# Stick-breaking attention: scores, softplus and suffix sums repacked from four PSUM banks into three, with the suffix sums done as high/low float32r matmuls

A Trainium2 kernel in raw Bass, reviewed for correctness before it was run.

## The reference

~~~python
import jax, jax.numpy as jnp
from jax import lax
import numpy as np
D_MODEL = 2048
BATCH = 1
SEQ = 256
DEPTH = 2
N_A_LAYERS = DEPTH // 2
N_B_LAYERS = DEPTH - N_A_LAYERS
POOL_WINDOWS = (2, 4, 8, 16)
N_POOL_GROUPS = len(POOL_WINDOWS)
POOL_GROUP_DIM = D_MODEL // N_POOL_GROUPS
HEAD_DIM = 128
N_HEADS = D_MODEL // HEAD_DIM
Q_BLOCK = 128
N_GROUPS = 4
EXPERTS_PER_GROUP = 4
N_EXPERTS = N_GROUPS * EXPERTS_PER_GROUP
TOP_K_IN_GROUP = 2
D_FF_EXPERT = D_MODEL // 4
EPS = 1e-6
kernel_name = "hybrid_pool_stickbreak_hmoe"
def rmsnorm(x, g):
    xf = x.astype(jnp.float32)
    y = xf * lax.rsqrt(jnp.mean(xf * xf, axis=-1, keepdims=True) + EPS)
    return (y * g.astype(jnp.float32)).astype(x.dtype)
def pool_mixer(x, pool_w, pool_scale):
    B, S, D = x.shape
    xf = x.reshape(B, S, N_POOL_GROUPS, POOL_GROUP_DIM).astype(jnp.float32)
    csum = jnp.cumsum(xf, axis=1)
    pos = jnp.arange(S)
    outs = []
    for gi, w in enumerate(POOL_WINDOWS):
        c = csum[:, :, gi]
        c_prev = jnp.pad(c, ((0, 0), (w, 0), (0, 0)))[:, :S]
        cnt = jnp.minimum(pos + 1, w).astype(jnp.float32)[None, :, None]
        outs.append((c - c_prev) / cnt - xf[:, :, gi])
    pooled = jnp.stack(outs, axis=2).astype(x.dtype)
    y = jnp.einsum("bsgc,gcd->bsgd", pooled, pool_w).reshape(B, S, D)
    return y * pool_scale
def head_rms(x, g):
    xf = x.astype(jnp.float32)
    y = xf * lax.rsqrt(jnp.mean(xf * xf, axis=-1, keepdims=True) + EPS)
    return (y * g.astype(jnp.float32)).astype(x.dtype)
def shared_kv(h, kv_norm, w_kv, k_norm):
    B, S, D = h.shape
    kv = rmsnorm(h, kv_norm) @ w_kv
    k, v = jnp.split(kv, 2, axis=-1)
    k = head_rms(k.reshape(B, S, N_HEADS, HEAD_DIM), k_norm)
    v = v.reshape(B, S, N_HEADS, HEAD_DIM)
    return k.transpose(0, 2, 1, 3), v.transpose(0, 2, 1, 3)
def stick_breaking(q, k, v):
    S = q.shape[2]
    scale = HEAD_DIM ** -0.5
    outs = []
    for b0 in range(0, S, Q_BLOCK):
        n_k = b0 + Q_BLOCK
        qb = q[:, :, b0:n_k]
        kb = k[:, :, :n_k]
        vb = v[:, :, :n_k]
        z = jnp.einsum("bhqd,bhkd->bhqk", qb, kb).astype(jnp.float32) * scale
        t_pos = b0 + jnp.arange(Q_BLOCK)
        s_pos = jnp.arange(n_k)
        causal = s_pos[None, :] < t_pos[:, None]
        log_keep = jnp.where(causal, jax.nn.log_sigmoid(-z), 0.0)
        after = lax.cumsum(log_keep, axis=3, reverse=True) - log_keep
        a = jnp.where(causal, jnp.exp(jax.nn.log_sigmoid(z) + after), 0.0)
        outs.append(jnp.einsum("bhqk,bhkd->bhqd", a.astype(vb.dtype), vb))
    return jnp.concatenate(outs, axis=2)
def stick_breaking_layer(x, k, v, w_q, q_norm, w_o):
    B, S, D = x.shape
    q = head_rms((x @ w_q).reshape(B, S, N_HEADS, HEAD_DIM), q_norm)
    o = stick_breaking(q.transpose(0, 2, 1, 3), k, v)
    return o.transpose(0, 2, 1, 3).reshape(B, S, D) @ w_o
def hier_moe(x, w_grp, b_grp, w_rt, b_rt, w_gate, w_up, w_down):
    B, S, D = x.shape
    T = B * S
    xt = x.reshape(T, D)
    grp_logits = (xt @ w_grp + b_grp).astype(jnp.float32)
    grp_prob = jax.nn.softmax(grp_logits, axis=-1)
    g_idx = jnp.argmax(grp_logits, axis=-1)
    g_w = jnp.take_along_axis(grp_prob, g_idx[:, None], axis=-1)
    exp_logits = (jnp.einsum("td,gde->tge", xt, w_rt) + b_rt).astype(jnp.float32)
    sel = jnp.take_along_axis(exp_logits, g_idx[:, None, None], axis=1)[:, 0]
    top_v, top_i = lax.top_k(sel, TOP_K_IN_GROUP)
    top_w = jax.nn.softmax(top_v, axis=-1) * g_w
    within = jnp.sum(jax.nn.one_hot(top_i, EXPERTS_PER_GROUP, dtype=jnp.float32)
                     * top_w[..., None], axis=1)
    gate = (jax.nn.one_hot(g_idx, N_GROUPS, dtype=jnp.float32)[:, :, None]
            * within[:, None, :]).reshape(T, N_EXPERTS).astype(x.dtype)
    h = jax.nn.silu(jnp.einsum("td,edf->tef", xt, w_gate)) * jnp.einsum("td,edf->tef", xt, w_up)
    y = jnp.einsum("tef,efd->td", h * gate[:, :, None], w_down)
    return y.reshape(B, S, D)
def setup_inputs(seed: int = 0) -> dict:
    key = jax.random.key(seed)
    ks = jax.random.split(key, 20)
    f32 = jnp.float32
    D, C, HD, F = D_MODEL, POOL_GROUP_DIM, HEAD_DIM, D_FF_EXPERT
    def nrm(k, shape, fan_in):
        return jax.random.normal(k, shape, f32) * fan_in ** -0.5
    def gain(k, shape):
        return 1.0 + 0.05 * jax.random.normal(k, shape, f32)
    return {
        "x": jax.random.normal(ks[0], (BATCH, SEQ, D), f32),
        "norm_mix": gain(ks[1], (DEPTH, D)),
        "norm_ffn": gain(ks[2], (DEPTH, D)),
        "pool_w": nrm(ks[3], (N_A_LAYERS, N_POOL_GROUPS, C, C), C),
        "pool_scale": gain(ks[4], (N_A_LAYERS, D)),
        "kv_norm": gain(ks[5], (D,)),
        "w_kv": nrm(ks[6], (D, 2 * D), D),
        "k_norm": gain(ks[7], (HD,)),
        "w_q": nrm(ks[8], (N_B_LAYERS, D, D), D),
        "q_norm": gain(ks[9], (N_B_LAYERS, HD)),
        "w_o": nrm(ks[10], (N_B_LAYERS, D, D), D),
        "moe_w_grp": nrm(ks[11], (DEPTH, D, N_GROUPS), D),
        "moe_b_grp": 0.01 * jax.random.normal(ks[12], (DEPTH, N_GROUPS), f32),
        "moe_w_rt": nrm(ks[13], (DEPTH, N_GROUPS, D, EXPERTS_PER_GROUP), D),
        "moe_b_rt": 0.01 * jax.random.normal(ks[14], (DEPTH, N_GROUPS, EXPERTS_PER_GROUP), f32),
        "moe_w_gate": nrm(ks[15], (DEPTH, N_EXPERTS, D, F), D),
        "moe_w_up": nrm(ks[16], (DEPTH, N_EXPERTS, D, F), D),
        "moe_w_down": nrm(ks[17], (DEPTH, N_EXPERTS, F, D), F),
    }
def reference(x, norm_mix, norm_ffn, pool_w, pool_scale, kv_norm, w_kv, k_norm,
              w_q, q_norm, w_o, moe_w_grp, moe_b_grp, moe_w_rt, moe_b_rt,
              moe_w_gate, moe_w_up, moe_w_down):
    h = x
    k = v = None
    for i in range(DEPTH):
        if i < N_A_LAYERS:
            h = h + pool_mixer(rmsnorm(h, norm_mix[i]), pool_w[i], pool_scale[i])
        else:
            j = i - N_A_LAYERS
            if j == 0:
                k, v = shared_kv(h, kv_norm, w_kv, k_norm)
            h = h + stick_breaking_layer(rmsnorm(h, norm_mix[i]), k, v,
                                         w_q[j], q_norm[j], w_o[j])
        h = h + hier_moe(rmsnorm(h, norm_ffn[i]), moe_w_grp[i], moe_b_grp[i],
                         moe_w_rt[i], moe_b_rt[i], moe_w_gate[i], moe_w_up[i],
                         moe_w_down[i])
    return h
_drawn_inputs = setup_inputs
def setup_inputs(seed=0):
    import zlib
    import numpy as np
    out = dict(_drawn_inputs(seed))
    spreads = {}
    factors = {'k_norm': 3.891, 'q_norm': 3.918, 'moe_b_grp': 5.177, 'moe_b_rt': 4.401}
    for name, (base, spread) in spreads.items():
        noise = np.random.default_rng([zlib.crc32(name.encode()), seed]).standard_normal(out[name].shape)
        drawn = base * np.exp(spread * noise) if base else spread * noise
        out[name] = __import__('jax').numpy.asarray(drawn.astype(out[name].dtype))
    for name, factor in factors.items():
        out[name] = (out[name] * factor).astype(out[name].dtype)
    return out
~~~

## The kernel before

This version passed the check below.

Parts that the change does not touch are left out, as marked.

~~~python
from contextlib import ExitStack
import numpy as np
import concourse.bass as bass
from concourse import mybir
F32 = mybir.dt.float32
BF16 = mybir.dt.bfloat16
I32 = mybir.dt.int32
ALU = mybir.AluOpType
ACT = mybir.ActivationFunctionType
AX_X = mybir.AxisListType.X
P = 128
SEQ = 256
D = 2048
NT = SEQ // P
KD = D // P
NG = 4
GD = D // NG
WINDOWS = (2, 4, 8, 16)
HD = 128
NH = D // HD
HG = NH // NG
EXP = 16
EPG = EXP // NG
FF = 512
KF = FF // P
CAP = 64
NPAIR = EXP // 2
NBLK = 4
BLK = D // NBLK
SLOTS = 12
PAIR_SLOTS = 2 * SLOTS
EXTRA = 5
EARLY = 2
WIDE = SLOTS + EXTRA
PEELED = 3
AHEAD = PEELED * PAIR_SLOTS
FIRST = WIDE + EARLY
EARLY_LOADS = (6, 7)
ROUND = [m for m in range(FIRST) if m not in EARLY_LOADS]
BEFORE = {m: m - WIDE if m - FIRST >= WIDE else ROUND[m - FIRST] for m in range(FIRST, AHEAD)}
# ... lines 41 to 44 left out
PLACES = {m: place_of(m) for m in range(AHEAD)}
EXTRA_USES = [sum(1 for m in range(AHEAD) if PLACES[m] == ("extra", j)) for j in range(EXTRA)] + [1] * EARLY
def use_of(m):
    return 1 + use_of(BEFORE[m]) if m in BEFORE else 0
OLD_XR = 18
ISSUE_ORDER = [[0, 1, 2, 3, 4, 5, 8, 9, 10, 11, 12, *EARLY_LOADS, 13, 14, 15, 16, 17, OLD_XR],
               [OLD_XR, 0, 1, 2, 3, 4, 5, 8, 9, 10, 11, 12, *EARLY_LOADS, 13, 14, 15, 16, 17]]
MOE_SLOTS = NPAIR * PAIR_SLOTS - sum(EXTRA_USES)
UNIT_BUFS = 3
EPS = 1e-6
BIG = 1e30
F32R = mybir.dt.float32r
ZC = SEQ + P
C_ID, C_TRI, C_IOTA = 0, 128, 256
C_TIE = C_IOTA + CAP
C_STACK = C_TIE + 16
C_EARLY = C_STACK + 20
C_NSUF, C_NONE, C_ADD = C_EARLY, C_EARLY + 128, C_EARLY + 256
C_END = C_ADD + ZC
REACH = 16
BAND = P + REACH + P
V_MIX, V_Q, V_KV, V_FFN, V_HEAD, V_END = 0, 16, 32, 48, 80, 82
def constant_table():
    c = np.zeros((P, C_END), np.float32)
    row, col = np.arange(P)[:, None], np.arange(P)[None, :]
    c[:, C_ID:C_ID + P] = row == col
    c[:, C_TRI:C_TRI + P] = row < col
    c[:, C_NSUF:C_NSUF + P] = -(row >= col).astype(np.float32)
    c[:, C_NONE:C_NONE + P] = -1.0
# ... lines 74 to 83 left out
        m = ((src <= dst) & (src > dst - w)) / np.minimum(dst + 1, w) - (src == dst)
        out[:, g, :P + REACH], out[:, g, P + REACH:] = m[:P, :P + REACH], m[P:, P:]
    return out.reshape(P, NG * BAND)
def build(nc, x, norm_mix, norm_ffn, pool_w, pool_scale, kv_norm, w_kv, k_norm, w_q, q_norm, w_o,
          w_grp, b_grp, w_rt, b_rt, w_gate, w_up, w_down, table, bands, out):
    with ExitStack() as ctx:
        def sb(name, shape, dt=F32):
            return ctx.enter_context(nc.sbuf_tensor(name, shape, dt))
        def sem(name):
            return ctx.enter_context(nc.semaphore(name))
        ring = sb("ring", [P, SLOTS, 2048])
        resid = sb("resid", [P, NT, D])
        const = sb("const", [P, C_END])
        vecs = sb("vecs", [P, V_END])
        ffn_gain = sb("ffn_gain", [P, 2, KD])
        bias = sb("bias", [P, 2, 20])
        w_route = sb("w_route", [P, 2 * KD * 20 + 12])
        ssq_part = sb("ssq_part", [P, NT, NBLK])
        ssq = sb("ssq", [P, NT])
        rs = sb("rs", [P, NT])
        rs_rest = sb("rs_rest", [P, NT])
        rs_parts = sb("rs_parts", [P, NT, 3], BF16)
        slot_scale = sb("slot_scale", [CAP, 2, 2])
        half = sb("half", [P, NT * HG])
        head_ssq = sb("head_ssq", [P, NT, HG])
        head_rs = sb("head_rs", [P, NT, HG])
# ... lines 110 to 114 left out
        KB = 1024
        ARENA = -(-nc.sbuf_base // 32) * 32
        sb("arena", [P, 102 * KB // 4])
        def at(offset, name, shape, dt=F32):
            return nc.alloc_sbuf_tensor_at(name, shape, dt, offset=ARENA + offset)
        xs = at(0, "xs", [P, 2, KD, SEQ], F32R)
# ... lines 121 to 131 left out
        scale_3 = at(90 * KB, "scale_3", [P, BLK])
        scale_rows = [scale_012[:, 0, :], scale_012[:, 1, :], scale_012[:, 2, :], scale_3[:, :]]
        xr = at(56 * KB, "xr", [P, 8, SEQ])
        xr_all = at(56 * KB, "xr_all", [P, KD, SEQ])
        parts = at(72 * KB, "parts", [P, 3, NT, D], BF16)
        rest = at(96 * KB, "rest", [P, NT, BLK])
        junk = at(100 * KB, "junk", [P, BLK], BF16)
        oT = at(56 * KB, "oT", [P, NH, SEQ])
        kT = at(72 * KB, "kT", [P, HG, SEQ])
        qT = at(76 * KB, "qT", [P, HG, SEQ])
        vrow = at(80 * KB, "vrow", [P, NT, HG * HD])
        raw = at(84 * KB, "raw", [P, NT, HG, HD])
        lnk = at(88 * KB, "lnk", [P, HG, ZC])
        soft = at(94 * KB, "soft", [P, HG, ZC])
        att = soft
        squares = at(100 * KB, "squares", [P, HG, HD])
        junk_att = at(88 * KB, "junk_att", [P, D])
        y_hi = at(0, "y_hi", [P, NBLK, BLK], F32R)
        xg = at(8 * KB, "xg", [P, 2, KD, CAP])
        silu_g = at(16 * KB, "silu_g", [CAP, FF])
        hid = at(18 * KB, "hid", [CAP, FF])
        hidT = at(20 * KB, "hidT", [P, 2, KF, CAP])
        pick = at(31 * KB, "pick", [P, NT, 2, CAP], BF16)
        logitsT = at(24 * KB, "logitsT", [P, SEQ])
        putT = at(25 * KB, "putT", [P, SEQ], F32R)
        lg = at(26 * KB, "lg", [P, NT, 20])
# ... lines 158 to 184 left out
        ps = ctx.enter_context(nc.psum_tensor("ps", [P, 8, 512], F32))
# ... lines 186 to 189 left out
        FIRST_SCALES = ps[0:CAP, 5, 506:512]
# ... lines 191 to 247 left out
                for l in range(2)]
        proj_out = sem("proj_out")
        sq_done = sem("sq_done")
        head_sums = sem("head_sums")
        head_rs_done = sem("head_rs_done")
        head_normed = sem("head_normed")
        heads_turned = sem("heads_turned")
        heads_out = sem("heads_out")
        z_done = sem("z_done")
        act_step = sem("act_step")
        ln_done = sem("ln_done")
        soft_done = sem("soft_done")
        cum_done = sem("cum_done")
        shift_done = sem("shift_done")
        att_done = sem("att_done")
        o_done = sem("o_done")
        o_out = sem("o_out")
        stored = sem("stored")
        START_MOE = [NG, NG + MOE_SLOTS + NG * SLOTS + NBLK * 4]
        START_ATT = START_MOE[0] + MOE_SLOTS
        START_O = START_ATT + NG * SLOTS
        UNIT_ATT = 2 * NG
        UNIT_O = UNIT_ATT + 2 * NG * SLOTS
        ADD_BASE = [8, 16 + 8 * NPAIR]
        ADD_O = 8 + 8 * NPAIR
        TURN_ROUTE = [8, 24]
        TURN_ATT = 16
        TILE0_ATT = NG
        TILE0_O = NG + 3 * NG
        SSQ = [2, 2 + 8, 2 + 8 + 2, 2 + 8 + 2 + 8]
        TABLES = 16 * 6
        ROUTES = 16 * 6
        VECS, IDENT, W_ROUTE, GAINS, BIASES = 1, 2, 4, 5, 6
# ... lines 281 to 286 left out
        RING_OF = {}
        EXTRA_OF = {}
# ... lines 289 to 294 left out
        LOAD_OF = {r: m for m, r in RING_OF.items()}
# ... lines 296 to 307 left out
        WIDE_FROM = 4
# ... lines 309 to 327 left out
        WARM_START, WARM_BANDS, WARM_ROUTE, WARM_PICK, WARM_UNITS = 56, 16, 16, 6, 4
        BAND_BANKS = (0, 1, 2, 3, 0, 1, 6, 7)
        TURN_AT = 11
        WS_EXTRA = 3
        EXTRA_BUFS = [extra[:, j, :] for j in (1, 2, 0, 3, 4)] + [early[j][:, :] for j in range(EARLY)]
        LAST_UNITS = (UNIT_ATT, UNIT_O + 8 * NBLK)
        XS_HALF_READ = (4, UNIT_O + 8 * (NBLK - 1) + 4)
        def last_use(l, b):
            return max(u for u in range(LAST_UNITS[l]) if u % UNIT_BUFS == b) + 1
        MIX_BANKS = (4, 2)
        PUT_BANKS = ((4, 5), (2, 3), (4, 5), (6, 7))
        X_BANKS = (2, 3, 0, 1, 2, 3, 6, 7)
        LAST_DOWN = (16, 20)
        HALF = BLK // 2
        LAST = EXP - 1
        def last_y_ps(c, h):
            return ps[CAP * h:CAP * h + CAP, 1, 0:HALF] if c % 2 == 0 else ps[CAP * h:CAP * h + CAP, 0, HALF:2 * HALF]
        def in_tiles(s, t, c):
            half = parts[:, s, t, c // 2 * 1024:(c // 2 + 1) * 1024].rearrange("q (j p) -> q j p", j=8)
            return half[:, :, 64 * (c % 2):64 * (c % 2) + 64]
        def rest_tiles(t):
            return rest[:, t].rearrange("q (j p) -> q j p", j=8)
        def resid_tiles(t, c):
            return resid[:, t, c * BLK:(c + 1) * BLK].rearrange("q (p j) -> q j p", j=8)
        def resid_top(t, c):
            return resid[:, t, c * BLK:(c + 1) * BLK].bitcast(BF16).rearrange("q (p j h) -> q j p h", j=8, h=2)[:, :, :, 1]
        def rest_top(t):
            return rest[:, t].bitcast(BF16).rearrange("q (j p h) -> q j p h", j=8, h=2)[:, :, :, 1]
        block = ctx.enter_context(nc.Block())
        @block.sync
        def _(sp):
            def load(n, src, dst=None, i=0, per=0):
                if n >= SLOTS:
                    before, value = when_read(n - SLOTS)
                    sp.wait_ge(before, value + i * per * (2 if before is unit_lo else 1))
                sp.dma_start(four(n) if dst is None else dst, src).then_inc(slot_loaded[n % SLOTS], 16)
            def expert_load(l, e, m):
                if m < 8:
# ... lines 366 to 376 left out
            def moe(l):
                n0 = START_MOE[l]
                for m in ISSUE_ORDER[l] + list(range(FIRST, AHEAD)):
                    e, part = m // SLOTS, m % SLOTS
                    if m in EXTRA_OF:
# ... lines 382 to 395 left out
                        sp.dma_start(row.rearrange("p (k c) -> p k c", k=4) if part < 8 else row,
                                     expert_load(l, e, part)).then_inc(extra_loaded[j], 16)
                    else:
                        n = n0 + RING_OF[m]
# ... lines 400 to 443 left out
            sp.dma_start(vec_rows[V_MIX:V_Q + KD, :], norm_mix.rearrange("l (k p) -> (l k) p", p=P)).then_inc(table_loaded, 16)
            sp.dma_start(const[:, 0:C_EARLY], table[:, 0:C_EARLY]).then_inc(table_loaded, 16)
            sp.dma_start(vec_rows[V_KV:V_KV + KD, :], kv_norm.rearrange("(k p) -> k p", p=P)).then_inc(table_loaded, 16)
            sp.dma_start(vec_rows[V_FFN:V_FFN + 2 * KD, :], norm_ffn.rearrange("l (k p) -> (l k) p", p=P)).then_inc(table_loaded, 16)
# ... lines 448 to 465 left out
            group(0, START_ATT, 0)
            sp.dma_start(const[:, C_EARLY:C_END], table[:, C_EARLY:C_END]).then_inc(late_loaded, 16)
            with sp.Fori(1, NG) as g:
                group(g, START_ATT + SLOTS, g - 1)
# ... lines 470 to 531 left out
        def _(act):
# ... lines 533 to 569 left out
            def second(l, c, t):
                act.wait_ge(rest_done[t], NBLK * l + c + 1)
                nc.scalar.activation(in_tiles(1, t, c), rest_top(t), ACT.Copy).then_inc(mid_done[t], 1)
            def moe(l, between=None):
                n0 = NPAIR * PAIR_SLOTS * l
# ... lines 575 to 579 left out
                def expert_in(i, b):
# ... lines 581 to 585 left out
                    nc.scalar.activation(hidT[:, b], ps[:, 1 - b, 0:KF * CAP].rearrange("p (k s) -> p k s", k=KF),
                                         ACT.Copy).then_inc(hidT_done, 1)
                def y_out(b, c, y):
                    h = c % 2
                    nc.scalar.activation(y[CAP * b:CAP * b + CAP, c, :], ps[CAP * h:CAP * h + CAP, 2 + c // 2, :],
                                         ACT.Copy).then_inc(y_hi_done, 1)
                def pair(i):
                    for b in range(2):
                        expert_in(i, b)
                        if b == 0:
                            nc.scalar.activation(putT[:, :], ps[:, 1, SEQ:2 * SEQ], ACT.Copy).then_inc(putT_done, 1)
                        act.wait_ge(slot_read, n0 + SLOTS * (2 * i + b + 1))
                        for c in range(NBLK):
# ... lines 599 to 601 left out
                def last_pairs(between=None):
                    pair(NPAIR - 2)
                    for b in range(2):
# ... lines 605 to 609 left out
                        nc.scalar.activation(hidT[:, b], ps[:, 0, 0:KF * CAP].rearrange("p (k s) -> p k s", k=KF),
                                             ACT.Copy).then_inc(hidT_done, 1)
                        if b == 0:
                            nc.scalar.activation(last_putT[:, :], ps[:, 0, SEQ:2 * SEQ], ACT.Copy).then_inc(putT_done, 1)
                    act.wait_ge(slot_read, n0 + SLOTS * (LAST - 1) + LAST_DOWN[1])
                    for c in range(NBLK):
                        y_out(0, c, last_y_hi)
                    def last_y(c):
                        act.wait_ge(slot_read, n0 + SLOTS * LAST + 8 + c + 1)
                        for h in range(2):
                            nc.scalar.activation(last_y_hi[CAP:2 * CAP, c, h * HALF:(h + 1) * HALF],
                                                 last_y_ps(c, h), ACT.Copy).then_inc(y_hi_done, 1)
                    for c in range(NBLK):
                        last_y(c)
                    if between is not None:
                        between()
                    act.wait_ge(mix_done, 8 * NPAIR * (l + 1) - 1)
                    nc.scalar.activation(resid[:, 0, 3 * BLK:], ps[:, PUT_BANKS[3][0], :], ACT.Copy).then_inc(row0_added, 1)
                act.wait_ge(route_dve, 3 * (l + 1))
                count = act.value_load(flags[0:1, l:l + 1], min_val=0, max_val=SEQ)
                with act.If(count > CAP):
                    last_pairs()
                    with act.Fori(0, EXP) as e:
                        for t in range(NT):
# ... lines 634 to 637 left out
                            nc.scalar.activation(o_hidT[:, :, :], ps[:, 2, :].rearrange("p (k s) -> p k s", k=KF),
                                                 ACT.Copy).then_inc(over[l]["hidT"], 1)
                    act.wait_ge(over[l]["added"], 4 * NT * EXP)
                    if between is not None:
# ... lines 642 to 703 left out
            def projected(g, kind):
                for t in range(NT):
                    if t == 0:
                        act.wait_ge(tile0_done, TILE0_ATT + 3 * g + kind + 1)
                    else:
                        act.wait_ge(unit_used, UNIT_ATT + 24 * g + 8 * kind + 8)
                    dst = vrow[:, t, :] if kind == 2 else raw[:, t].rearrange("p h d -> p (h d)")
                    nc.scalar.activation(dst, ps[:, 4 + t, :], ACT.Copy, scale=rs[:, t:t + 1]).then_inc(proj_out, 1)
            def heads(g, kind):
                for t in range(NT):
                    act.wait_ge(heads_turned, 4 * g + 2 * kind + t + 1)
                    nc.scalar.activation((kT, qT)[kind][:, :, t * P:(t + 1) * P],
                                         ps[:, 6 + t, :].rearrange("p (h q) -> p h q", h=HG),
                                         ACT.Copy, scale=vecs[:, V_HEAD + kind:V_HEAD + kind + 1]).then_inc(heads_out, 1)
            def exp_terms(g):
                act.wait_ge(z_done, g + 1)
                nc.scalar.activation(lnk[:, :, :], ps[:, 0:HG, 0:ZC], ACT.Abs).then_inc(act_step, 1)
                act.wait_ge(act_step, 2 * g + 1)
                nc.scalar.activation(lnk[:, :, :], lnk[:, :, :], ACT.Exp, scale=-1.0).then_inc(act_step, 1)
            def log_terms(g):
                act.wait_ge(act_step, 2 * g + 2)
                nc.scalar.activation(lnk[:, :, :], lnk[:, :, :], ACT.Ln, bias=1.0).then_inc(ln_done, 1)
            def weights(g):
                act.wait_ge(shift_done, g + 1)
                nc.scalar.activation(att[:, :, :], lnk[:, :, :], ACT.Exp).then_inc(att_done, 1)
            def square_rows(t):
                act.wait_ge(ssq_done, SSQ[1] + t)
                nc.scalar.activation(junk_att[:, :], resid[:, t, :], ACT.Square,
                                     accum_out=ssq[:, t:t + 1]).then_inc(ssq_done, 1)
            def group(g, i, first=False, last=False):
                G = g + i
                def units(*js):
                    for j in js:
                        att_unit(g, j, True, i)
                if first:
                    square_rows(0)
                else:
                    units(2)
                    exp_terms(G - 1)
                    units(3)
                    log_terms(G - 1)
                units(4, 5)
                if first:
                    square_rows(1)
                units(6, 7, 8, 9)
                if first:
                    act.wait_ge(rs_done, 3)
                projected(G, 0)
                units(10, 11)
                if not first:
                    weights(G - 1)
                units(12, 13)
                heads(G, 0)
                units(14, 15, 16, 17)
                projected(G, 1)
                units(18, 19, 20, 21)
                heads(G, 1)
# ... lines 761 to 769 left out
            def turned_hi(b):
                act.wait_ge(turned, TURN_ATT + b + 1)
                nc.scalar.activation(xs[:, 0, 2 * b:2 * b + 2, :],
                                     ps[:, X_BANKS[b], :].rearrange("p (k t) -> p k t", k=2),
                                     ACT.Copy).then_inc(xs_hi, 1)
            def lead_in():
                att_unit(0, 0)
# ... lines 777 to 792 left out
            def o_chunk(c):
                if c == 0:
                    act.wait_ge(unit_used, UNIT_O)
                if c < 3:
                    act.wait_ge(o_out, 2 * c + 2)
                    nc.scalar.activation(xs[:, 0, 4 * c:4 * c + 4, :], oT[:, 4 * c:4 * c + 4, :],
                                         ACT.Copy).then_inc(xs_hi, 1)
                else:
                    for b in range(2):
                        act.wait_ge(o_done, 2 * c + b + 1)
                        nc.scalar.activation(xs[:, 0, 12 + 2 * b:14 + 2 * b, :].rearrange("p h t -> p (h t)"), ps[:, 6 + b, :],
                                             ACT.Copy).then_inc(xs_hi, 1)
            o_chunk(0)
            o_chunk(1)
# ... lines 807 to 842 left out
        def _(dve):
# ... lines 844 to 850 left out
            def unit(u, n, h, gain=None, i=0, per_u=0):
# ... lines 852 to 854 left out
                if gain is None:
                    nc.vector.tensor_tensor(ws[:, b, 1], src, ws[:, b, 0].bitcast(F32), ALU.subtract).then_inc(unit_lo, 1)
                else:
                    for k in range(2):
# ... lines 859 to 862 left out
            def left(l, c, t):
# ... lines 864 to 867 left out
                nc.vector.tensor_tensor(rest_tiles(t), resid_tiles(t, c), resid_top(t, c),
                                        ALU.subtract).then_inc(rest_done[t], 1)
            def third(l, c):
                dve.wait_ge(rest_done[0], NBLK * l + c + 1)
                nc.vector.tensor_tensor(in_tiles(2, 0, c), rest_tiles(0), rest_top(0),
                                        ALU.subtract).then_inc(lo_done[0], 1)
            def router_rows(l, c):
                dve.wait_ge(turned, TURN_ROUTE[l] + 2 * c + 2)
                nc.vector.tensor_copy(xr[:, 4 * (c % 2) + 2:4 * (c % 2) + 4, :],
                                      ps[:, turn_bank(l, c) + 1, :].rearrange("p (k t) -> p k t", k=2)).then_inc(xr_dve, 1)
            def mean_square(n, whole):
                dve.wait_ge(ssq_done, SSQ[n])
                if not whole:
                    step(nc.vector.tensor_reduce(ssq[:, :], ssq_part[:, :, :], AX_X, ALU.add))
                nc.vector.tensor_scalar(ssq[:, :], ssq[:, :], 1.0 / D, EPS, ALU.mult, ALU.add).then_inc(ms_done, 1)
            def moe(l, between=None):
                n0 = NPAIR * PAIR_SLOTS * l
# ... lines 885 to 893 left out
                LOGITS = lg_ps.rearrange("p t (r e) -> p t r e", r=5)
                ROWS = lg[:, :, :].rearrange("p t (r e) -> p (t r) e", r=5)
                ROWS_PS = lg_ps.rearrange("p t (r e) -> p (t r) e", r=5)
# ... lines 897 to 899 left out
                GROUP = group_hot[:, :, :]
# ... lines 901 to 1064 left out
                with dve.If(most_count > CAP):
# ... lines 1066 to 1068 left out
                    for n in range(4 * NT):
                        t, k = n // 4, 4 * (n % 4)
                        dve.wait_ge(over[l]["rows"], n + 1)
                        nc.vector.tensor_tensor(xr_all[:, k:k + 4, t * P:(t + 1) * P],
                                                ps[:, n, :].rearrange("p (k s) -> p k s", k=4),
                                                per_feature(ffn_gain[:, l, k:k + 4], 4, P),
                                                ALU.mult).then_inc(over[l]["xr"], 1)
                    with dve.Fori(0, EXP) as e:
                        for t in range(NT):
                            dve.wait_ge(over[l]["silu"], NT * e + t + 1)
                            nc.vector.scalar_tensor_tensor(out=o_hid[:, :], in0=ps[:, 1, :], scalar=rs[:, t:t + 1],
                                                           in1=o_silu[:, :], op0=ALU.mult,
                                                           op1=ALU.mult).then_inc(over[l]["hid"], 1)
                            dve.wait_ge(over[l]["down"], NT * e + t + 1)
                            for c in range(NBLK):
                                rb = resid[:, t, c * BLK:(c + 1) * BLK]
                                nc.vector.scalar_tensor_tensor(
                                    out=rb, in0=ps[:, 4 + c, :], scalar=over_gate[:, t, bass.ds(e, 1)],
                                    in1=rb, op0=ALU.mult, op1=ALU.add).then_inc(over[l]["added"], 1)
                            dve.wait_ge(over[l]["added"], 4 * NT * e + 4 * t + 4)
                    if between is not None:
# ... lines 1090 to 1109 left out
            def route_weights():
                dve.wait_ge(vec_turned, 2)
                for l in range(2):
                    nc.vector.tensor_tensor(
                        w_route[:, 320 * l:320 * l + 320].rearrange("p (k r e) -> p k r e", r=5, e=4),
                        ps[:, 6 + l, 0:320].rearrange("p (e r k) -> p k r e", e=4, r=5),
                        vecs[:, V_FFN + KD * l:V_FFN + KD * l + KD].unsqueeze(2).unsqueeze(3).to_broadcast([P, KD, 5, 4]),
                        ALU.mult).then_inc(vec_done, 1)
                nc.vector.tensor_copy(ffn_gain[:, :, :].rearrange("p l (h j) -> p l h j", j=8),
                                      ps[:, 6, 320:352].rearrange("p (j l h) -> p l h j", j=8, l=2)).then_inc(vec_done, 1)
                nc.vector.tensor_copy(bias[:, :, :].rearrange("p l e -> p (l e)"), ps[:, 7, 320:360]).then_inc(vec_done, 1)
            def mixed_in(g, t):
# ... lines 1122 to 1126 left out
                mixed = ps[:, MIX_BANKS[g % 2] + t, :]
                nc.vector.tensor_tensor(mixed, mixed, scale_rows[g], ALU.mult).then_inc(mixed_done, 1)
                rb = resid[:, t, g * BLK:(g + 1) * BLK]
                dve.wait_ge(mixed_done, 2 * g + t + 1)
                nc.vector.tensor_tensor(rb, rb, mixed, ALU.add).then_inc(resid_added, 1)
            mean_square(0, True)
            dve.wait_ge(rs_done, 1)
# ... lines 1134 to 1186 left out
            def head_squares(g, kind):
                for t in range(NT):
                    dve.wait_ge(proj_out, 6 * g + 2 * kind + t + 1)
                    nc.vector.tensor_tensor(squares[:, :, :], raw[:, t], raw[:, t], ALU.mult).then_inc(sq_done, 1)
                    dve.wait_ge(sq_done, 8 * g + 4 * kind + 2 * t + 1)
                    nc.vector.tensor_reduce(head_ssq[:, t, :], squares[:, :, :], AX_X, ALU.add).then_inc(sq_done, 1)
                    dve.wait_ge(sq_done, 8 * g + 4 * kind + 2 * t + 2)
                nc.vector.tensor_scalar(head_ssq[:, :, :], head_ssq[:, :, :], 1.0 / HD, EPS,
                                        ALU.mult, ALU.add).then_inc(head_sums, 1)
            def head_scale(g, kind):
                dve.wait_ge(head_rs_done, 2 * g + kind + 1)
                nc.vector.tensor_tensor(raw[:, :, :, :], raw[:, :, :, :],
                                        head_rs[:, :, :].unsqueeze(3).to_broadcast([P, NT, HG, HD]),
                                        ALU.mult).then_inc(head_normed, 1)
            def softplus(g):
                dve.wait_ge(ln_done, g + 1)
                nc.vector.scalar_tensor_tensor(out=soft[:, :, :], in0=ps[:, 0:HG, 0:ZC], scalar=0.0, in1=lnk[:, :, :],
                                               op0=ALU.max, op1=ALU.add).then_inc(soft_done, 1)
            def masked(g):
                dve.wait_ge(late_loaded, 16)
                dve.wait_ge(soft_done, 2 * g + 1)
                nc.vector.scalar_tensor_tensor(out=soft[:, :, :],
                                               in0=const[:, C_ADD:C_ADD + ZC].unsqueeze(1).to_broadcast([P, HG, ZC]),
                                               scalar=0.0, in1=soft[:, :, :], op0=ALU.is_ge,
                                               op1=ALU.mult).then_inc(soft_done, 1)
            def shift(g):
                dve.wait_ge(cum_done, g + 1)
                nc.vector.tensor_tensor(lnk[:, :, :], ps[:, 0:HG, 0:ZC],
                                        const[:, C_ADD:C_ADD + ZC].unsqueeze(1).to_broadcast([P, HG, ZC]),
                                        ALU.add).then_inc(shift_done, 1)
            def outputs(g):
                for b in range(2):
                    dve.wait_ge(o_done, 2 * g + b + 1)
                    nc.vector.tensor_copy(oT[:, bass.ds(HG * g + 2 * b, 2), :],
                                          ps[:, 6 + b, :].rearrange("p (h q) -> p h q", h=2)).then_inc(o_out, 1)
            def group(g, i, first=False, last=False):
                G = g + i
                def units(*js):
                    for j in js:
                        att_unit(g, j, i)
                if not first:
                    units(2, 3)
                    softplus(G - 1)
                units(4, 5)
                if first:
                    mean_square(2, True)
                else:
                    masked(G - 1)
                units(6, 7, 8, 9)
                head_squares(G, 0)
                units(10)
                head_scale(G, 0)
                units(11)
                if not first:
                    shift(G - 1)
                units(12, 13, 14, 15, 16, 17)
                if not first:
                    outputs(G - 1)
                head_squares(G, 1)
                units(18)
                head_scale(G, 1)
# ... lines 1248 to 1255 left out
            def turned_lo(b):
                dve.wait_ge(xs_hi, 8 + b + 1)
                nc.vector.tensor_tensor(xs[:, 1, 2 * b:2 * b + 2, :],
                                        ps[:, X_BANKS[b], :].rearrange("p (k t) -> p k t", k=2),
                                        xs[:, 0, 2 * b:2 * b + 2, :].bitcast(F32), ALU.subtract).then_inc(xs_lo, 1)
            def lead_in():
                att_unit(0, 0)
# ... lines 1263 to 1278 left out
            def o_chunk(c):
                if c < 3:
                    dve.wait_ge(xs_hi, 16 + c + 1)
                    nc.vector.tensor_tensor(xs[:, 1, 4 * c:4 * c + 4, :], oT[:, 4 * c:4 * c + 4, :],
                                            xs[:, 0, 4 * c:4 * c + 4, :].bitcast(F32), ALU.subtract).then_inc(xs_lo, 1)
                else:
                    for b in range(2):
                        k = 12 + 2 * b
                        dve.wait_ge(xs_hi, 16 + c + b + 1)
                        nc.vector.tensor_tensor(xs[:, 1, k:k + 2, :].rearrange("p h t -> p (h t)"), ps[:, 6 + b, :],
                                                xs[:, 0, k:k + 2, :].rearrange("p h t -> p (h t)").bitcast(F32),
                                                ALU.subtract).then_inc(xs_lo, 1)
            o_chunk(0)
            o_chunk(1)
# ... lines 1293 to 1303 left out
            for c in range(NBLK):
# ... lines 1305 to 1307 left out
                for t in range(NT):
# ... lines 1309 to 1312 left out
                    rb = resid[:, t, c * BLK:(c + 1) * BLK]
                    nc.vector.tensor_tensor(rb, rb, ps[:, 4 + t, :], ALU.add).then_inc(resid_added, 1)
                if c + 1 < NBLK:
                    o_unit(8 * c + 10)
# ... lines 1317 to 1330 left out
        def _(pe):
            mm = nc.tensor.matmul
            def unit(u, tiles, first, last_unit, free=None, i=0, per_u=0, bank=4):
                pe.wait_ge(unit_lo, u + 1 + i * per_u)
                b = u % UNIT_BUFS
# ... lines 1336 to 1364 left out
            def route_block(l, c):
# ... lines 1366 to 1375 left out
                if c == NBLK - 1:
                    last.then_inc(route_mm, 1)
            def keep_clock(n, bank=3):
                for _ in range(n):
                    for c in (0, P):
                        mm(ps[:, bank, c:c + P], counters[:, 1, :], counters[:, 1, :], start=True, stop=True)
            def moe(l, between=None):
# ... lines 1383 to 1423 left out
                PICKS = NPAIR * l
                XG = EXP * l
# ... lines 1426 to 1689 left out
            pe.wait_ge(table_loaded, TABLES)
            nc.tensor.transpose(ps[:, 4, 0:V_END], vec_rows[0:V_END, :], const[0:V_END, C_ID:C_ID + V_END]).then_inc(vec_turned, 1)
            for t in range(NT):
                pe.wait_ge(x_loaded[t], 16)
# ... lines 1694 to 1726 left out
            moe(0, lambda: turn_pair(0))
            def att_unit(g, j, i=0, first=False):
                kind = j // 8
                def evacuated(t):
# ... lines 1731 to 1733 left out
                    pe.wait_ge(xs_lo, 8 + j + 1)
                unit(UNIT_ATT + 24 * g + j, (2 * (j % 8), 2 * (j % 8) + 1), j % 8 == 0, j % 8 == 7, evacuated, i, 24)
            TURN_BESIDE = ((1, 2, 3), (4, 5), (6, 7), (), (), (), (), ())
            def turn_heads(g, kind):
                pe.wait_ge(head_normed, 2 * g + kind + 1)
                for t in range(NT):
                    for h in range(HG):
                        last = nc.tensor.transpose(ps[:, 6 + t, h * P:(h + 1) * P], raw[:, t, h, :], ident)
                    last.then_inc(heads_turned, 1)
            def scores(g):
                pe.wait_ge(heads_out, 4 * g + 4)
                for h in range(HG):
                    mm(ps[:, h, 0:SEQ], kT[:, h, 0:P], qT[:, h, :], start=True, stop=False, skip_group_check=True)
                    last = mm(ps[:, h, SEQ:ZC], kT[:, h, P:SEQ], qT[:, h, P:SEQ], start=False, stop=True,
                              skip_group_check=True)
                last.then_inc(z_done, 1)
            def suffix_sums(g):
                pe.wait_ge(late_loaded, 16)
                pe.wait_ge(soft_done, 2 * g + 2)
                for h in range(HG):
                    mm(ps[:, h, 0:ZC], const[:, C_NSUF:C_NSUF + P], soft[:, h, :], start=False, stop=False,
                       skip_group_check=True)
                    last = mm(ps[:, h, P:SEQ], const[:, C_NONE:C_NONE + P], soft[:, h, SEQ:ZC], start=False, stop=True,
                              skip_group_check=True)
                last.then_inc(cum_done, 1)
            def mix_values(g):
                pe.wait_ge(att_done, g + 1)
                for h in range(HG):
                    c = (h % 2) * SEQ
                    mm(ps[:, 6 + h // 2, c:c + SEQ], vrow[:, 0, h * P:(h + 1) * P], att[:, h, 0:SEQ], start=True,
                       stop=False)
                    last = mm(ps[:, 6 + h // 2, c + P:c + SEQ], vrow[:, 1, h * P:(h + 1) * P], att[:, h, SEQ:ZC],
                              start=False, stop=True)
                    if h % 2:
                        last.then_inc(o_done, 1)
            def group(g, i, first):
                G = g + i
                if not first:
                    scores(G - 1)
                for j in range(8):
                    if first:
                        for b in TURN_BESIDE[j]:
                            turn_pair(b)
                        if j == 0:
# ... lines 1778 to 1801 left out
            def o_unit(j):
                def free(t):
                    if j == 0:
                        pe.wait_ge(proj_out, 6 * NG - 1 + t)
                    else:
                        pe.wait_ge(resid_added, ADD_O + 2 * (j // 8 - 1) + t + 1)
                if j < 8 and j % 2 == 0 or j == 7:
                    pe.wait_ge(xs_lo, 16 + j // 2 + 1 + j % 2)
                unit(UNIT_O + j, (2 * (j % 8), 2 * (j % 8) + 1), j % 8 == 0, j % 8 == 7, free)
            scores(NG - 1)
            for j in range(4):
                o_unit(j)
            suffix_sums(NG - 1)
            o_unit(4)
            o_unit(5)
            pe.wait_ge(heads_out, 4 * NG)
            pe.wait_ge(proj_out, 6 * NG)
            mix_values(NG - 1)
            o_unit(6)
            o_unit(7)
            for c in range(1, NBLK):
                for j in range(4):
                    o_unit(8 * c + j)
                if c == 1:
                    pe.wait_ge(shift_done, NG)
                turn_block(1, c - 1)
                for j in range(4, 8):
                    o_unit(8 * c + j)
                route_block(1, c - 1)
            turn_block(1, NBLK - 1)
            moe(1)
_INS = ["x", "norm_mix", "norm_ffn", "pool_w", "pool_scale", "kv_norm", "w_kv", "k_norm", "w_q", "q_norm", "w_o",
        "moe_w_grp", "moe_b_grp", "moe_w_rt", "moe_b_rt", "moe_w_gate", "moe_w_up", "moe_w_down"]
def kernel(**inputs):
    import concourse.bacc as bacc
    from concourse.bass_utils import run_bass_kernel_spmd
    nc = bacc.Bacc("TRN2", target_bir_lowering=False, num_devices=1, dynamic_dma_scratch_size=1024)
    arrays, args = {}, []
    tables = {"constant_table": constant_table(), "band_table": band_table()}
    for name in [*_INS, *tables]:
        a = tables[name] if name in tables else np.ascontiguousarray(inputs[name])
        arrays[f"in_{name}"] = a
        args.append(nc.dram_tensor(f"in_{name}", a.shape, mybir.dt.from_np(a.dtype), kind="ExternalInput").ap())
    out = nc.dram_tensor("out_rows", (1, SEQ, D), F32, kind="ExternalOutput").ap()
# ... lines 1846 to 1849 left out
~~~

## The change

The scores of a head group move from four 384-column regions into three full 512-column banks: two heads' first-key scores in each of banks 0 and 1, and all four heads' last-key scores in bank 2. Each triangular suffix-sum matmul then covers a whole bank. The softplus tile is split into a rounded float32r part (ScalarE) and a float32r remainder (VectorE), and the triangular and all-minus-one weights are rounded in place to float32r, so the suffix sums avoid full fp32 matmuls. The last group keeps the fp32 form.

~~~diff
--- before.py
+++ after.py
@@ -57,9 +57,9 @@
 ZC = SEQ + P
 C_ID, C_TRI, C_IOTA = 0, 128, 256
 C_TIE = C_IOTA + CAP
 C_STACK = C_TIE + 16
-C_EARLY = C_STACK + 20
+C_EARLY = C_STACK + 24
 C_NSUF, C_NONE, C_ADD = C_EARLY, C_EARLY + 128, C_EARLY + 256
 C_END = C_ADD + ZC
 REACH = 16
 BAND = P + REACH + P
@@ -92,9 +92,11 @@
         def sem(name):
             return ctx.enter_context(nc.semaphore(name))
         ring = sb("ring", [P, SLOTS, 2048])
         resid = sb("resid", [P, NT, D])
+        CONST = nc.sbuf_base
         const = sb("const", [P, C_END])
+        suffix_r = nc.alloc_sbuf_tensor_at("suffix_r", [P, 2, P], F32R, offset=CONST + 4 * C_NSUF)
         vecs = sb("vecs", [P, V_END])
         ffn_gain = sb("ffn_gain", [P, 2, KD])
         bias = sb("bias", [P, 2, 20])
         w_route = sb("w_route", [P, 2 * KD * 20 + 12])
@@ -140,10 +142,12 @@
         kT = at(72 * KB, "kT", [P, HG, SEQ])
         qT = at(76 * KB, "qT", [P, HG, SEQ])
         vrow = at(80 * KB, "vrow", [P, NT, HG * HD])
         raw = at(84 * KB, "raw", [P, NT, HG, HD])
-        lnk = at(88 * KB, "lnk", [P, HG, ZC])
-        soft = at(94 * KB, "soft", [P, HG, ZC])
+        lnk = at(88 * KB, "lnk", [P, 3, 4 * P])
+        soft = at(94 * KB, "soft", [P, 3, 4 * P])
+        soft_hi = at(88 * KB, "soft_hi", [P, 3, 4 * P], F32R)
+        soft_lo = at(94 * KB, "soft_lo", [P, 3, 4 * P], F32R)
         att = soft
         squares = at(100 * KB, "squares", [P, HG, HD])
         junk_att = at(88 * KB, "junk_att", [P, D])
         y_hi = at(0, "y_hi", [P, NBLK, BLK], F32R)
@@ -256,8 +260,11 @@
         z_done = sem("z_done")
         act_step = sem("act_step")
         ln_done = sem("ln_done")
         soft_done = sem("soft_done")
+        suffix_done = sem("suffix_done")
+        soft_hi_done = sem("soft_hi_done")
+        soft_lo_done = sem("soft_lo_done")
         cum_done = sem("cum_done")
         shift_done = sem("shift_done")
         att_done = sem("att_done")
         o_done = sem("o_done")
@@ -341,8 +348,16 @@
         HALF = BLK // 2
         LAST = EXP - 1
         def last_y_ps(c, h):
             return ps[CAP * h:CAP * h + CAP, 1, 0:HALF] if c % 2 == 0 else ps[CAP * h:CAP * h + CAP, 0, HALF:2 * HALF]
+        def first_keys(z, h):
+            return z[:, h // 2, (h % 2) * SEQ:(h % 2) * SEQ + SEQ]
+        def last_keys(z, h):
+            return z[:, 2, h * P:h * P + P]
+        def all_first_keys(z):
+            return z[:, 0:2, :].rearrange("p b (h c) -> p (b h) c", h=2)
+        def all_last_keys(z):
+            return z[:, 2, :].rearrange("p (h c) -> p h c", h=HG)
         def in_tiles(s, t, c):
             half = parts[:, s, t, c // 2 * 1024:(c // 2 + 1) * 1024].rearrange("q (j p) -> q j p", j=8)
             return half[:, :, 64 * (c % 2):64 * (c % 2) + 64]
         def rest_tiles(t):
@@ -716,16 +731,19 @@
                                          ps[:, 6 + t, :].rearrange("p (h q) -> p h q", h=HG),
                                          ACT.Copy, scale=vecs[:, V_HEAD + kind:V_HEAD + kind + 1]).then_inc(heads_out, 1)
             def exp_terms(g):
                 act.wait_ge(z_done, g + 1)
-                nc.scalar.activation(lnk[:, :, :], ps[:, 0:HG, 0:ZC], ACT.Abs).then_inc(act_step, 1)
+                nc.scalar.activation(lnk[:, :, :], ps[:, 0:3, :], ACT.Abs).then_inc(act_step, 1)
                 act.wait_ge(act_step, 2 * g + 1)
                 nc.scalar.activation(lnk[:, :, :], lnk[:, :, :], ACT.Exp, scale=-1.0).then_inc(act_step, 1)
             def log_terms(g):
                 act.wait_ge(act_step, 2 * g + 2)
                 nc.scalar.activation(lnk[:, :, :], lnk[:, :, :], ACT.Ln, bias=1.0).then_inc(ln_done, 1)
+            def rounded(g):
+                act.wait_ge(soft_done, 3 * g + 3)
+                nc.scalar.activation(soft_hi[:, :, :], soft[:, :, :], ACT.Copy).then_inc(soft_hi_done, 1)
             def weights(g):
-                act.wait_ge(shift_done, g + 1)
+                act.wait_ge(shift_done, 2 * g + 2)
                 nc.scalar.activation(att[:, :, :], lnk[:, :, :], ACT.Exp).then_inc(att_done, 1)
             def square_rows(t):
                 act.wait_ge(ssq_done, SSQ[1] + t)
                 nc.scalar.activation(junk_att[:, :], resid[:, t, :], ACT.Square,
@@ -744,9 +762,15 @@
                     log_terms(G - 1)
                 units(4, 5)
                 if first:
                     square_rows(1)
-                units(6, 7, 8, 9)
+                    act.wait_ge(late_loaded, 16)
+                    nc.scalar.activation(suffix_r[:, :, :], const[:, C_NSUF:C_NSUF + 2 * P].rearrange("p (a c) -> p a c", a=2),
+                                         ACT.Copy).then_inc(suffix_done, 1)
+                units(6)
+                if not first:
+                    rounded(G - 1)
+                units(7, 8, 9)
                 if first:
                     act.wait_ge(rs_done, 3)
                 projected(G, 0)
                 units(10, 11)
@@ -1199,21 +1223,28 @@
                                         head_rs[:, :, :].unsqueeze(3).to_broadcast([P, NT, HG, HD]),
                                         ALU.mult).then_inc(head_normed, 1)
             def softplus(g):
                 dve.wait_ge(ln_done, g + 1)
-                nc.vector.scalar_tensor_tensor(out=soft[:, :, :], in0=ps[:, 0:HG, 0:ZC], scalar=0.0, in1=lnk[:, :, :],
+                nc.vector.scalar_tensor_tensor(out=soft[:, :, :], in0=ps[:, 0:3, :], scalar=0.0, in1=lnk[:, :, :],
                                                op0=ALU.max, op1=ALU.add).then_inc(soft_done, 1)
             def masked(g):
                 dve.wait_ge(late_loaded, 16)
-                dve.wait_ge(soft_done, 2 * g + 1)
-                nc.vector.scalar_tensor_tensor(out=soft[:, :, :],
-                                               in0=const[:, C_ADD:C_ADD + ZC].unsqueeze(1).to_broadcast([P, HG, ZC]),
-                                               scalar=0.0, in1=soft[:, :, :], op0=ALU.is_ge,
-                                               op1=ALU.mult).then_inc(soft_done, 1)
+                dve.wait_ge(soft_done, 3 * g + 1)
+                seen = const[:, C_ADD:C_ADD + P].unsqueeze(1).to_broadcast([P, HG, P])
+                for part in (all_first_keys(soft)[:, :, 0:P], all_last_keys(soft)):
+                    nc.vector.scalar_tensor_tensor(out=part, in0=seen, scalar=0.0, in1=part, op0=ALU.is_ge,
+                                                   op1=ALU.mult).then_inc(soft_done, 1)
+            def remainder(g):
+                dve.wait_ge(soft_hi_done, g + 1)
+                nc.vector.tensor_tensor(soft_lo[:, :, :], soft[:, :, :], soft_hi[:, :, :].bitcast(F32),
+                                        ALU.subtract).then_inc(soft_lo_done, 1)
             def shift(g):
                 dve.wait_ge(cum_done, g + 1)
-                nc.vector.tensor_tensor(lnk[:, :, :], ps[:, 0:HG, 0:ZC],
-                                        const[:, C_ADD:C_ADD + ZC].unsqueeze(1).to_broadcast([P, HG, ZC]),
+                nc.vector.tensor_tensor(all_first_keys(lnk), all_first_keys(ps),
+                                        const[:, C_ADD:C_ADD + SEQ].unsqueeze(1).to_broadcast([P, HG, SEQ]),
+                                        ALU.add).then_inc(shift_done, 1)
+                nc.vector.tensor_tensor(all_last_keys(lnk), all_last_keys(ps),
+                                        const[:, C_ADD:C_ADD + P].unsqueeze(1).to_broadcast([P, HG, P]),
                                         ALU.add).then_inc(shift_done, 1)
             def outputs(g):
                 for b in range(2):
                     dve.wait_ge(o_done, 2 * g + b + 1)
@@ -1231,9 +1262,12 @@
                 if first:
                     mean_square(2, True)
                 else:
                     masked(G - 1)
-                units(6, 7, 8, 9)
+                units(6, 7)
+                if not first:
+                    remainder(G - 1)
+                units(8, 9)
                 head_squares(G, 0)
                 units(10)
                 head_scale(G, 0)
                 units(11)
@@ -1742,28 +1776,36 @@
                     last.then_inc(heads_turned, 1)
             def scores(g):
                 pe.wait_ge(heads_out, 4 * g + 4)
                 for h in range(HG):
-                    mm(ps[:, h, 0:SEQ], kT[:, h, 0:P], qT[:, h, :], start=True, stop=False, skip_group_check=True)
-                    last = mm(ps[:, h, SEQ:ZC], kT[:, h, P:SEQ], qT[:, h, P:SEQ], start=False, stop=True,
+                    mm(first_keys(ps, h), kT[:, h, 0:P], qT[:, h, :], start=True, stop=False, skip_group_check=True)
+                    last = mm(last_keys(ps, h), kT[:, h, P:SEQ], qT[:, h, P:SEQ], start=True, stop=False,
                               skip_group_check=True)
                 last.then_inc(z_done, 1)
-            def suffix_sums(g):
-                pe.wait_ge(late_loaded, 16)
-                pe.wait_ge(soft_done, 2 * g + 2)
-                for h in range(HG):
-                    mm(ps[:, h, 0:ZC], const[:, C_NSUF:C_NSUF + P], soft[:, h, :], start=False, stop=False,
-                       skip_group_check=True)
-                    last = mm(ps[:, h, P:SEQ], const[:, C_NONE:C_NONE + P], soft[:, h, SEQ:ZC], start=False, stop=True,
-                              skip_group_check=True)
+            def suffix_sums(g, split=True):
+                if split:
+                    pe.wait_ge(suffix_done, 1)
+                    pe.wait_ge(soft_lo_done, g + 1)
+                else:
+                    pe.wait_ge(soft_done, 3 * g + 3)
+                parts_of = (soft_hi, soft_lo) if split else (soft,)
+                weights_of = suffix_r if split else const[:, C_NSUF:C_NSUF + 2 * P].rearrange("p (a c) -> p a c", a=2)
+                for bank in range(3):
+                    for part in parts_of:
+                        mm(ps[:, bank, :], weights_of[:, 0, :], part[:, bank, :], start=False, stop=False, skip_group_check=True)
+                for bank in range(2):
+                    for part in parts_of:
+                        last = mm(ps[:, bank, :].rearrange("p (h c) -> p h c", h=2)[:, :, P:SEQ], weights_of[:, 1, :],
+                                  part[:, 2, bank * SEQ:bank * SEQ + SEQ], start=False, stop=part is parts_of[-1],
+                                  skip_group_check=True)
                 last.then_inc(cum_done, 1)
             def mix_values(g):
                 pe.wait_ge(att_done, g + 1)
                 for h in range(HG):
                     c = (h % 2) * SEQ
-                    mm(ps[:, 6 + h // 2, c:c + SEQ], vrow[:, 0, h * P:(h + 1) * P], att[:, h, 0:SEQ], start=True,
+                    mm(ps[:, 6 + h // 2, c:c + SEQ], vrow[:, 0, h * P:(h + 1) * P], first_keys(att, h), start=True,
                        stop=False)
-                    last = mm(ps[:, 6 + h // 2, c + P:c + SEQ], vrow[:, 1, h * P:(h + 1) * P], att[:, h, SEQ:ZC],
+                    last = mm(ps[:, 6 + h // 2, c + P:c + SEQ], vrow[:, 1, h * P:(h + 1) * P], last_keys(att, h),
                               start=False, stop=True)
                     if h % 2:
                         last.then_inc(o_done, 1)
             def group(g, i, first):
@@ -1810,9 +1852,9 @@
                 unit(UNIT_O + j, (2 * (j % 8), 2 * (j % 8) + 1), j % 8 == 0, j % 8 == 7, free)
             scores(NG - 1)
             for j in range(4):
                 o_unit(j)
-            suffix_sums(NG - 1)
+            suffix_sums(NG - 1, split=False)
             o_unit(4)
             o_unit(5)
             pe.wait_ge(heads_out, 4 * NG)
             pe.wait_ge(proj_out, 6 * NG)
@@ -1822,9 +1864,9 @@
             for c in range(1, NBLK):
                 for j in range(4):
                     o_unit(8 * c + j)
                 if c == 1:
-                    pe.wait_ge(shift_done, NG)
+                    pe.wait_ge(shift_done, 2 * NG)
                 turn_block(1, c - 1)
                 for j in range(4, 8):
                     o_unit(8 * c + j)
                 route_block(1, c - 1)
~~~

## The check

The check is the build for the chip, then a run in the instruction-level simulator with its race detector on. The run must end, and the outputs must be finite and agree with the reference within bounds. The ways it can end:

A. it passes
B. a data race: two accesses to the same memory (SBUF, PSUM or DRAM) that nothing orders, a PSUM bank conflict among them
C. a semaphore race: a wait that different increments can meet, or an increment or clear that is not ordered with a wait and can change what the wait sees
D. deadlock or hang: instructions wait on each other for ever, whether the build finds the cycle, the simulator stops, or the run times out
E. NaN or inf turns up in an output or on the way
F. wrong values: finite, but they differ from the reference by more than the check allows
G. a read of memory that was never written or still holds another tile's data, or an access out of bounds
H. the build refuses the kernel: no space, an operand or instruction that the hardware rules do not allow, or a check of the builder such as low-precision accumulation
I. the chip stops the program with an error

## The review, before the run

**PSUM accumulation in banks 0 to 2 (least trusted).** `scores` leaves z in PSUM, and `suffix_sums` adds to it with `start=False`. The Trainium skill's PSUM page says a start matmul clears the written-bits of the whole 2 KiB bank on the quadrants it writes, not only those of its own columns. A later non-start matmul overwrites wherever the bit is clear.

The old code kept one head per bank. It used `start=True` on columns 0:256 and `start=False` on 256:384, so each bank had exactly one start. Because that version passed, the simulator must clear beyond the written columns. Otherwise the `start=False` write would have added to stale data on later trips.

The new code issues `mm(first_keys(ps, h), ..., start=True, stop=False, ...)` and `mm(last_keys(ps, h), ..., start=True, stop=False, ...)` for every head:
- Bank 0: head 0 writes 0:256, then head 1's start clears the bank and sets only 256:512. Bank 1 does the same with heads 2 and 3.
- Bank 2: four starts at 0, 128, 256 and 384. Only 384:512 keeps its bits.

The z data survives this, so `Abs` and `softplus` still read correct scores. The first `mm(ps[:, bank, :], weights_of[:, 0, :], part[:, bank, :], start=False, ...)` then overwrites columns 0:256 of banks 0 and 1 and columns 0:384 of bank 2. It adds only in the remainder.

For those columns the exponent becomes minus the suffix sum, without z. This hits first keys of heads 0 and 2 and last keys of heads 0, 1 and 2, in every group. The `split=False` path has the same fault. `skip_group_check=True` silences the group check.

With `q_norm` and `k_norm` scaled by about 3.9 each, z has a spread near 15, so losing it changes the weights grossly. The result stays finite: exp of a non-positive sum, or of −BIG, is at most 1.

**Aliased SBUF.** The chain is:
1. `softplus` reads lnk.
2. `rounded` overwrites lnk as `soft_hi` after `soft_done >= 3g+3`.
3. `remainder` writes `soft_lo` over soft after `soft_hi_done`.
4. PE reads both after `soft_lo_done`.
5. `shift` writes lnk after `cum_done`.
6. `weights` writes att over `soft_lo` after `shift_done >= 2g+2`.

Every step is ordered.

**Constants.** `C_EARLY` is 360, so `suffix_r` starts 1440 bytes into const, a multiple of 32. The in-place rounding waits on `late_loaded`, and -1 and 0 survive it exactly. The final fp32 call skips `suffix_done`, but PE waited on it in an earlier group.

**Counts.** `soft_done` rises 1+2 per group against waits of 3g+1 and 3g+3. `shift_done` rises 2 per group against 2g+2, and PE's wait is `2 * NG`. `act_step` is unchanged.

**Scores WAR.** `scores` of the next group waits on `heads_out`, which ScalarE raises after `weights` has waited for both shift increments. Ordered.

**Deadlock.** `rounded` follows unit 6 and `remainder` follows unit 7. With three unit buffers PE must have consumed unit 4 before `suffix_sums`. Its place in `group` is not shown, which leaves a small risk. ScalarE's new `late_loaded` wait in the first group depends only on MoE slots already read.

**Shapes and layout.** lnk and soft stay at 6144 bytes. `all_first_keys` merges strides 512 and 256 cleanly. The cross term reads `part[:, 2, bank * SEQ:...]`, heads 2b and 2b+1, matching the output bank. Its output is [P, 2, 128] against a [P, 256] moving operand, equal in element count, so a build refusal is unlikely. The causal mask over the first 128 columns serves both diagonal blocks.

**float32r.** All three operand tensors are written through F32R outputs, as `xs` is elsewhere. High plus remainder keeps ample precision.

Chances: A 3%, B 1%, C 1%, D 3%, E 1%, F 86%, G 1%, H 4%, I 0%.

Forecast: F

## The result

The version read memory that it had not written, or went out of bounds.

~~~text
RuntimeError: Attempt to read data for sbuf tensor const (id: 8) accessed memory that's potentially conflicting with
  - suffix_r_49 (line 98, 
~~~

## The repair

A later version passed the same check. Against the failing version:

~~~diff
--- before.py
+++ after.py
@@ -1771,30 +1771,30 @@
             def turn_heads(g, kind):
                 pe.wait_ge(head_normed, 2 * g + kind + 1)
                 for t in range(NT):
                     for h in range(HG):
                         last = nc.tensor.transpose(ps[:, 6 + t, h * P:(h + 1) * P], raw[:, t, h, :], ident)
                     last.then_inc(heads_turned, 1)
             def scores(g):
                 pe.wait_ge(heads_out, 4 * g + 4)
                 for h in range(HG):
-                    mm(first_keys(ps, h), kT[:, h, 0:P], qT[:, h, :], start=True, stop=False, skip_group_check=True)
-                    last = mm(last_keys(ps, h), kT[:, h, P:SEQ], qT[:, h, P:SEQ], start=True, stop=False,
+                    mm(first_keys(ps, h), kT[:, h, 0:P], qT[:, h, :], start=(h % 2 == 0), stop=False, skip_group_check=True)
+                    last = mm(last_keys(ps, h), kT[:, h, P:SEQ], qT[:, h, P:SEQ], start=(h == 0), stop=False,
                               skip_group_check=True)
                 last.then_inc(z_done, 1)
             def suffix_sums(g, split=True):
                 if split:
                     pe.wait_ge(suffix_done, 1)
                     pe.wait_ge(soft_lo_done, g + 1)
                 else:
                     pe.wait_ge(soft_done, 3 * g + 3)
                 parts_of = (soft_hi, soft_lo) if split else (soft,)
-                weights_of = suffix_r if split else const[:, C_NSUF:C_NSUF + 2 * P].rearrange("p (a c) -> p a c", a=2)
+                weights_of = suffix_r if split else suffix_r[:, :, :].bitcast(F32)
                 for bank in range(3):
                     for part in parts_of:
                         mm(ps[:, bank, :], weights_of[:, 0, :], part[:, bank, :], start=False, stop=False, skip_group_check=True)
                 for bank in range(2):
                     for part in parts_of:
                         last = mm(ps[:, bank, :].rearrange("p (h c) -> p h c", h=2)[:, :, P:SEQ], weights_of[:, 1, :],
                                   part[:, 2, bank * SEQ:bank * SEQ + SEQ], start=False, stop=part is parts_of[-1],
                                   skip_group_check=True)
                 last.then_inc(cum_done, 1)
~~~

## Which parts matter

Each of these was run through the same check:

- only the part of the repair at lines 1780 to 1781 (from `mm(first_keys(ps, h), kT[:, h, 0:P], qT[:, h, :], start=True, stop=Fal`) of the failing version: read memory that it had not written, or went out of bounds, as before
- only the part of the repair at lines 1791 to 1791 (from `weights_of = suffix_r if split else const[:, C_NSUF:C_NSUF + 2 * P].re`) of the failing version: gave wrong values ("output 0 (1, 256, 2048): relative error 6.377e-01 (under 2e-2 is asked for); farthest at (0, 252, 1334): 4.288625717163086 for -2.5445055961608887")

## Why

**What stopped the run.** The change gives one stretch of SBUF two names. `suffix_r` is allocated with `offset=CONST + 4 * C_NSUF` and shape `[P, 2, P]`. With `C_EARLY` = 256 + 64 + 16 + 24 = 360, it covers `const` columns 360 to 615, bytes 1440 to 2463 of the tensor's row. `C_ADD` begins at column 616, just past it.

The order of events in the code is:
1. The table DMA fills `const[:, C_EARLY:C_END]` under the name `const`.
2. In its first group ScalarE reads `const[:, C_NSUF:C_NSUF + 2 * P]` and writes the same bytes as `suffix_r`. By the message and the two part runs, the simulator counts the bytes as `suffix_r`'s from this write on.
3. The split calls of `suffix_sums` read `suffix_r`, the owner.
4. The tail call `suffix_sums(NG - 1, split=False)`, with g = 3, selects `const[:, C_NSUF:C_NSUF + 2 * P].rearrange("p (a c) -> p a c", a=2)`. It reads the bytes under the old name.

Step 4 fits the message: a read of "sbuf tensor const" conflicts with "suffix_r_49 (line 98,". Line 98 of the changed file is the `suffix_r` allocation, counted from the diff's hunk header.

Other reads through `const` are not the cause. `masked` and `shift` start at `C_ADD`, outside the overlap. ScalarE's own read comes before its write. The run with only line 1791 repaired kept all of these and was not refused.

**Which repair line removes it.** `suffix_r[:, :, :].bitcast(F32)` reads the same address under the owning name, still as fp32 for the fp32 `soft`. Without it, the flags-only run failed as before. The line turns off no check, and it hides no ordering hazard that the shown code reveals. ScalarE writes `suffix_r` before the later `ln_done` increments; `softplus` waits for those, and the tail call waits for `soft_done`.

**A second, independent fault.** With line 1791 alone repaired, the run finished with relative error 6.377e-01. The cause is the pair of score matmuls with `start=True` for every head. By the Trainium skill's PSUM page, a start matmul clears the written-bits of its whole bank in the quadrants it writes.

Head 1's start clears head 0's bits in bank 0, and head 3's clears head 2's in bank 1. In bank 2 only the last 128 columns keep theirs. The first whole-bank suffix matmul with `start=False` then overwrites z in columns 0:256 of banks 0 and 1 and 0:384 of bank 2.

The repair's `start=(h % 2 == 0)` and `start=(h == 0)` leave one start per bank. The other heads write where bits are clear, so they overwrite and set them, and the suffix sums then add everywhere. This part cures the numbers and has no bearing on the refused read.

The check reports the read first because values are compared only after the run ends. Both parts of the repair are needed.

**Not settled.** The message is cut off, so the refused instruction and any further list entries are not shown. That the 6.377e-01 comes wholly from lost z follows from the page and from the full repair passing; no bank contents are shown.

## On a chip

The refused read would probably do no harm on a chip: by the code, the `const` view and the repaired `suffix_r` view name the same, already written bytes, and the repaired version passed reading them, so only the checker objects to the name. The start flags found behind it would give wrong numbers with no error on trn2, by the PSUM page's measurement of one group's start clearing another group's bits.

## The review in hindsight

The review found a real fault, and the run with only line 1791 repaired confirms it: wrong values, from the `start=True` flags in `scores`. It forecast F because it took that for the first failure.

The missed step belongs beside two sentences that are right as written: "The final fp32 call skips `suffix_done`, but PE waited on it in an earlier group." and "-1 and 0 survive it exactly." Both ask whether the bytes are ready and have the right value. Neither asks under which tensor name they are read after `suffix_r` has written them. The review treated the overlap as harmless and gave G 1%.

Two printed lines would have shown it: `suffix_r = nc.alloc_sbuf_tensor_at(... offset=CONST + 4 * C_NSUF)` and, in the tail path, `const[:, C_NSUF:C_NSUF + 2 * P]`. Both cover columns 360 to 615, and the second is read after the first is written. The review checked order for lnk, soft and `const`, but for `const` it did not ask which name owns the bytes after the rounding.

A refused read stops the run before outputs are compared, so the G fault outranked the F fault.

## What to carry to other kernels

When a change lays a second tensor over part of an existing one, list every read through the old name and check that none touches the shared bytes after the new name has written them, unless the old name has written them again first; equal values and correct semaphores did not satisfy the simulator here. Look hardest at fallback or tail paths that keep the old operand, and read through the owner with a bitcast. When several accumulation groups are open at once in one PSUM bank, check that each fill of the bank has one start per quadrant, on the first matmul issued there (or, on trn2, a memset to 0.0 first and no start at all), and that the groups write disjoint columns. After finding one fault, keep looking for one that stops the run earlier.
